# A change to a kernel

A Trainium2 kernel in raw Bass. Each change is traced through the code before it is run; then its result is given, and at the end why.

## The inputs

From the reference program:

~~~python
D_MODEL = 1024
BATCH = 1
SEQ = 256
DEPTH = 2
HEAD_DIM = 64
Q_BLOCK = 128
ROPE_THETA = 10000.0
NORM_EPS = 1e-6
A_HEADS = 8
A_KV_HEADS = 2
IDX_HEADS = 4
IDX_DIM = 64
DSA_TOPK = 256
B_HEADS = 8
B_KV_HEADS = 2
SWA_WINDOW = 128
C_HEADS = 8
C_KV_HEADS = 2
CMP_STRIDE = 16
CMP_LEN = 2 * CMP_STRIDE
CMP_HIDDEN = 128
SLC_BLOCK = 64
SLC_TOPN = 16
NSA_WINDOW = 512
D_HEADS = 8
Q_LORA = 256
KV_LORA = 128
NOPE_DIM = 64
ROPE_DIM = 32
V_DIM = 64
N_EVEN = (DEPTH + 1) // 2
N_ODD = DEPTH // 2
AB_SPLITS = (A_HEADS * HEAD_DIM, A_KV_HEADS * HEAD_DIM, A_KV_HEADS * HEAD_DIM, IDX_HEADS * IDX_DIM, IDX_DIM, IDX_HEADS, A_HEADS * HEAD_DIM, B_HEADS * HEAD_DIM, B_KV_HEADS * HEAD_DIM, B_KV_HEADS * HEAD_DIM, B_HEADS * HEAD_DIM)
AB_COLS = sum(AB_SPLITS)
AB_WIDTH = (A_HEADS + B_HEADS) * HEAD_DIM
CD_SPLITS = (C_HEADS * HEAD_DIM,) + (C_KV_HEADS * HEAD_DIM,) * 6 + (C_HEADS * 3, C_HEADS * HEAD_DIM, Q_LORA, KV_LORA, ROPE_DIM, D_HEADS * V_DIM)
DEPTH_2 = 1
N_MOD = 6
def setup_inputs(seed=0):
    out = dict(first_inputs(seed))
    for name, value in second_inputs(seed + 1).items():
        if name != "x":
            out[name + "_2"] = value
    return out
def setup_inputs(seed=0):
    import zlib
    import numpy as np
    out = dict(_drawn_inputs(seed))
    spreads = {}
    factors = {'a_qk_norm': 8.0,
     'a_kidx_norm': 3.982,
     'b_qk_norm': 8.0,
     'b_sinks': 64.0,
     'cd_norm': 4.69,
     'c_q_norm': 8.0,
     'c_k_norm': 8.0,
     'c_cmp_pe': 4.367,
     'd_q_lat_norm': 8.0,
     'd_kv_lat_norm': 7.853,
     'd_nope_norm': 8.0,
     'd_rope_norm': 8.0,
     'norm1_g_2': 40.739,
     'lambda_q1_2': 8.0,
     'lambda_k1_2': 8.0,
     'lambda_q2_2': 3.318,
     'lambda_k2_2': 8.0,
     'subln_g_2': 200.0,
     'pool_scale_2': 4.389,
     'norm2_g_2': 24.718,
     'b_router_group_2': 44.443,
     'b_router_expert_2': 48.363,
     'final_g_2': 25.505}
    for name, (base, spread) in spreads.items():
        noise = np.random.default_rng([zlib.crc32(name.encode()), seed]).standard_normal(out[name].shape)
        drawn = base * np.exp(spread * noise) if base else spread * noise
        out[name] = jnp.asarray(drawn.astype(out[name].dtype))
    for name, factor in factors.items():
        out[name] = (out[name] * factor).astype(out[name].dtype)
    return out
~~~

## The kernel

This version passes the check below. Parts that the changes do not touch are left out, as marked.

~~~python
import math
from contextlib import ExitStack
import numpy as np
import concourse.bass as bass
from concourse import mybir
P = 128
D = 1024
SEQ = 256
NT = SEQ // P
KD = D // P
HD = 64
NEG = -1.0e30
# ... lines 13 to 27 left out
AB_WIDTHS = [452, 384, 512, 512, 512, 512]
# ... lines 29 to 41 left out
AB, AB_N = columns(AB_ORDER)
# ... lines 43 to 58 left out
UNITS = ([("B", g, t) for t in range(NT) for g in range(2)] + [("A", g, t) for t in range(NT) for g in range(2)],
# ... lines 60 to 62 left out
ALL_UNITS = [u for part in UNITS for u in part]
U0 = [0, 8, 16, 20, 24]
def build(nc, x, ab_w, ab_out_w, cd_w, cmp_w1, cmp_w2, uq_w, ukv_w, cd_out_w, ada_w, ada_b, in_w, pool_mt, pool_w,
# ... lines 66 to 69 left out
    with ctx:
# ... lines 71 to 88 left out
        def upto(name, n):
            return sem(name), before_stage.get(name, 0) + n
        def sem(name):
            name = stage_of.get(name, name)
            if name not in made:
                made[name] = ctx.enter_context(nc.semaphore("s_" + name))
            return made[name]
        ring = [sb(f"ring{i}", [P, SLOT]) for i in range(SLOTS)]
        X = sb("X", [P, NT, D])
        hT = sb("hT", [P, KD, SEQ])
        Y = sb("Y", [P, NT, AB_N])
        MOD = sb("MOD", [P, 6, D])
        QT = sb("QT", [P, 16, SEQ])
        probs = sb("probs", [P, SLOT])
        PB = probs[:, 0:2048].rearrange("p (a n) -> p a n", a=2)
        PTB = probs[:, 2048:4096].rearrange("p (a b n) -> p a b n", a=2, b=2)
# ... lines 105 to 114 left out
        mx, nmx, sm, rc, sk = [soft[:, 96 * i:96 * i + 96] for i in range(5)]
        top8 = sb("top8", [P, 8])
        tmp = sb("tmp", [P, 512])
# ... lines 118 to 123 left out
        lam = sb("lam", [P, 8])
# ... lines 125 to 129 left out
        banks = ctx.enter_context(nc.psum_tensor("banks", [P, 8, 512], F32))
        bank = [banks[:, i, :] for i in range(8)]
# ... lines 132 to 140 left out
        def small(name, rows=P):
            a, n = SM[name]
            return SMB[0:rows, a:a + n]
        ident = const("ident")
# ... lines 145 to 151 left out
        hid, sig = [QT[:, 4 * i:4 * i + 4, :] for i in range(2)]
        def ada_acc(c):
            a = 512 * ((c + 1) % 2)
# ... lines 155 to 164 stand in the diff
        XG = part(0, 1024, KD)
        SIG = qt_flat[64:128, 2048:2304]
        HID = qt_flat[0:64, 2304:2560]
# ... lines 168 to 194 left out
        half, first = KD // 2 * AB_WIDTHS[0], rows(ab_w, KD)[:, :, 0:AB_WIDTHS[0]]
# ... lines 196 to 231 left out
        def weights(name):
            return ring[index[name] % SLOTS]
# ... lines 234 to 236 left out
        def arrived(eng, name):
            i = index[name]
            eng.wait_ge(*upto(f"slot{i % SLOTS}", level[i]))
# ... lines 240 to 244 left out
        def index_relu(t, odd):
            K = P * (t + 1)
# ... lines 247 to 255 left out
        def expert_landed(eng, e, s, i, j):
# ... lines 257 to 259 left out
            first = isinstance(e, int) and e == 0
# ... lines 261 to 304 left out
        up3_homes = [(0, 1, chunk0[:, :]), (1, 2, C[:, dead:dead + 1024]), (3, 1, Y[:, 1, 2048:2560]),
                     (4, 1, SMB[:, late:late + 512]), (5, 1, latent[:, 0:512]), (6, 1, soft[:, :]), (7, 1, tmp[:, :])]
        block = ctx.enter_context(nc.Block())
# ... lines 308 to 314 stand in the diff
                sp.dma_start(X[:, t, :], x[t * P:(t + 1) * P, :]).then_inc(sem(f"ld_x{t}"), 16)
            load_x(0)
            sp.dma_start(C[:, 0:P], consts[:, 0:P]).then_inc(sem("ld_id"), 16)
# ... lines 318 to 320 left out
            for i, (name, parts, _) in enumerate(chunks):
# ... lines 322 to 337 left out
                if name == "win0":
                    sp.wait_ge(*upto("pv", U0[3]))
# ... lines 340 to 356 left out
            for j in range(6):
                if j == 3:
                    sp.wait_ge(*upto("e1_xn", NT))
                    load_third_up(1)
                    sp.wait_ge(*upto("e_rope", NT))
                    load_fourth_up(up3_homes[0:2])
                if j == 4:
                    sp.wait_ge(*upto("pT", U0[4]))
                    sp.wait_ge(*upto("pv", U0[4]))
# ... lines 366 to 372 left out
                if j == 5:
                    sp.wait_ge(*upto("post", U0[4]))
# ... lines 375 to 472 left out
        def _(act):
# ... lines 474 to 485 left out
            def turned_rows(tag, t, col=None):
                act.wait_ge(*upto(tag + "_T", 2 * t + 1))
                ts = slice(t * P, (t + 1) * P)
                if col is None:
                    act.activation(hT[:, 0:4, ts], bank[4 + 2 * t][:, :].rearrange("p (k n) -> p k n", k=4), ACT.Copy)\
                       .then_inc(sem(tag + "_Ta"), 1)
                    return
                a = SM[col][0]
                for k in range(4):
                    ins = act.activation(hT[:, k, ts], bank[4 + 2 * t][:, k * P:(k + 1) * P], ACT.Copy,
                                         scale=SMB[:, a + k:a + k + 1])
                ins.then_inc(sem(tag + "_Ta"), 1)
            def evac_cols(tag, total, own=None):
                for c in range(-(-total // 512)):
                    n = min(512, total - 512 * c)
                    act.wait_ge(*upto(tag + "_mm", 2 * c + 1))
                    act.activation(Y[:, 0, 512 * c:512 * c + n], bank[(2 * c) % 4][:, 0:n], ACT.Copy)\
                       .then_inc(sem(tag + "_Pa"), 1)
                    if own is not None and c >= own:
                        act.wait_ge(*upto(tag + "_Pv", c))
                        act.wait_ge(*upto(tag + "_mm", 2 * c + 2))
                        act.activation(Y[:, 1, 512 * c:512 * c + n], bank[(2 * c + 1) % 4][:, 0:n], ACT.Copy)\
                           .then_inc(sem(tag + "_Pv"), 1)
                    yield c
            def squares_of_x(name, t, at=0):
                sumsq(X[:, t, :], st[:, at + t:at + t + 1], name + "_ss", Y[:, t, D:2 * D])
            exps = [0]
            def exp_unit(u):
                kind, g, t = ALL_UNITS[u]
                K = SEQ if (t or kind == "E") else P
                act.wait_ge(*upto("nmx", u + 1))
                if u >= 2:
                    act.wait_ge(*upto("pT", u - 1))
                scale = 96 ** -0.5 if kind == "D" else 0.125
                for h in range(4):
                    act.activation(PB[:, u % 2, h * K:(h + 1) * K], score_of(u, h), ACT.Exp,
                                   bias=nmx[:, 4 * u + h:4 * u + h + 1], scale=scale,
                                   accum_out=sm[:, 4 * u + h:4 * u + h + 1]).then_inc(sem("exp"), 1)
# ... lines 524 to 530 stand in the diff
                b = turned_bank(u)
                act.activation(PTB[:, u % 2, 0:nb, :], banks[:, b:b + nb, :], ACT.Copy).then_inc(sem("ptA"), 1)
            def attention(part, after=lambda u: None, early=lambda: None, second=lambda: None, turned=lambda u: None):
                lo, hi = U0[part], U0[part + 1]
                exp_unit(lo)
                early()
                exp_unit(lo + 1)
                second()
                for u in range(lo, hi):
                    evac_PT(u)
                    turned(u)
                    if u + 2 < hi:
                        exp_unit(u + 2)
                    after(u)
# ... lines 545 to 555 left out
            act.activation(cs[:, 1, :], small("c_col"), ACT.Silu).then_inc(sem("c_e"), 1)
            def take(tag, at, widths, c, t, b, how=ACT.Copy, scale=1.0):
                act.wait_ge(*upto(tag + "_mm", 2 * c + t + 1))
                act.activation(Y[:, t, at[c]:at[c] + widths[c]], bank[b][:, 0:widths[c]], how, scale=scale)\
                   .then_inc(sem(tag + ("_Pv" if t else "_Pa")), 1)
# ... lines 561 to 580 left out
            act.activation(QT[:, 10:12, :], bank[4][:, :], ACT.Copy).then_inc(sem("abi_Ta"), 1)
            act.wait_ge(*upto("abi_T", 2))
            act.activation(QT[:, 12, :], bank[5][:, 0:256], ACT.Copy).then_inc(sem("abi_Ta"), 1)
# ... lines 584 to 592 left out
            act.activation(QT[:, 8:10, :], bank[4][:, :], ACT.Copy).then_inc(sem("abB_Ta"), 1)
            for i in range(2):
                act.wait_ge(*upto("abB_T", 2 + i))
                act.activation(QT[:, 4 + 2 * i:6 + 2 * i, :], bank[5 + i][:, :], ACT.Copy).then_inc(sem("abB_Ta"), 1)
# ... lines 597 to 599 left out
            def turned_queries():
                for i in range(2):
                    act.wait_ge(*upto("abA_T", 1 + i))
                    act.activation(QT[:, 2 * i:2 * i + 2, :], bank[4 + 2 * i][:, :], ACT.Copy).then_inc(sem("abA_Ta"), 1)
# ... lines 604 to 632 left out
            act.activation(tmp[:, 0:128], bank[5][:, 0:128], ACT.Copy).then_inc(sem("cmp_c"), 1)
# ... lines 634 to 644 left out
            for half in range(2):
                act.wait_ge(*upto("ukv_mm", half + 1))
                b3 = bank[2 + half][:, :].rearrange("p (h d) -> p h d", h=4)
                act.activation(Dk[:, 0, :].rearrange("p (h d) -> p h d", h=8)[:, 4 * half:4 * half + 4, 0:64],
                               b3[:, :, 0:64], ACT.Copy).then_inc(sem("d_a"), 1)
                act.activation(Dv[:, 0, 256 * half:256 * half + 256].rearrange("p (h d) -> p h d", h=4),
                               b3[:, :, 64:128], ACT.Copy).then_inc(sem("d_a"), 1)
# ... lines 652 to 654 left out
            act.activation(Dq[0][:, 0:512], bank[7][:, :], ACT.Copy).then_inc(sem("d_a"), 1)
            act.wait_ge(*upto("uq_mm", 2))
            for t in range(NT):
                act.activation(Dq[t][:, 512:768], bank[2][:, 256 * t:256 * t + 256], ACT.Copy).then_inc(sem("d_a"), 1)
# ... lines 659 to 670 left out
            act.activation(QT[:, 4:6, :], bank[4][:, :], ACT.Copy).then_inc(sem("cdc_Ta"), 1)
            act.wait_ge(*upto("cdc_T", 3))
            act.activation(QT[:, 2:4, :], bank[7][:, :], ACT.Copy).then_inc(sem("cdc_Ta"), 1)
# ... lines 674 to 683 left out
            def turned_compressed():
                for t in range(NT):
                    act.wait_ge(*upto("c_T", t + 1))
                    act.activation(scrB[:, P * t:P * t + P], bank[4 + t][:, 0:P], ACT.Copy).then_inc(sem("c_Ta"), 1)
# ... lines 688 to 699 left out
            attention(2)
            for t in range(NT):
                turned_rows("cdm", t)
            act.wait_ge(*upto("lam", 2))
            act.activation(lam[:, 2:4], lam[:, 0:2], ACT.Exp).then_inc(sem("lam_e"), 1)
            for t in range(NT):
# ... lines 706 to 713 stand in the diff
            def heads_squared(t):
# ... lines 715 to 721 stand in the diff
            last_squares(0, 0)
            last_squares(1, 0)
            last_squares(0, 1)
# ... lines 725 to 737 left out
            def silu_gates(e, first=False):
                for c in range(FC):
# ... lines 740 to 742 left out
                    act.activation(sig[:, c, :], bank[c][:, 0:SEQ], ACT.Silu).then_inc(sem("hid_e"), 1)
            def take_tokens(q, half):
                act.wait_ge(*upto("g_x", 2 * q + half + 1))
                act.wait_ge(*upto("g_gu", 4 * q))
                act.activation(XG[:, 4 * half:4 * half + 4, :],
                               bank[3 * half][:, :].rearrange("p (k n) -> p k n", k=4), ACT.Copy).then_inc(sem("g_xc"), 1)
# ... lines 749 to 753 left out
            def take_hidden(e):
# ... lines 755 to 757 left out
                act.activation(HG, hidden_psum(e // 4)[:, 0:128], ACT.Copy).then_inc(sem("g_hc"), 1)
# ... lines 759 to 778 left out
        def _(v):
            count = {}
            def go(ins, name):
                ins.then_inc(sem(name), 1)
                count[name] = count.get(name, 0) + 1
            def link(ins, name="dve"):
                go(ins, name)
                v.wait_ge(*upto(name, count[name]))
# ... lines 787 to 795 left out
            def turned_rows(tag, t, col=None):
                v.wait_ge(*upto(tag + "_T", 2 * t + 2))
                dst = hT[:, 4:8, t * P:(t + 1) * P]
                src = bank[5 + 2 * t][:, :].rearrange("p (k n) -> p k n", k=4)
                if col is None:
                    go(v.tensor_copy(dst, src), tag + "_Tv")
                else:
                    a = SM[col][0]
                    go(v.tensor_tensor(dst, src, bc_dim(SMB[:, a + 4:a + 8], 4, P), ALU.mult), tag + "_Tv")
            def evac_cols(tag, total, cs_):
                for c in cs_:
                    n = min(512, total - 512 * c)
                    v.wait_ge(*upto(tag + "_mm", 2 * c + 2))
                    go(v.tensor_copy(Y[:, 1, 512 * c:512 * c + n], bank[(2 * c + 1) % 4][:, 0:n]), tag + "_Pv")
            def scale_x(name, t, rows_=None):
                v.wait_ge(*upto(name + "_ss", t + 1))
                means(1, 1.0 / D, a=t)
                rooted()
                if rows_ is None:
                    go(v.tensor_scalar(Y[:, t, 0:D], X[:, t, :], rs[:, t:t + 1], None, ALU.mult), name + "_xn")
                else:
                    go(v.scalar_tensor_tensor(out=Y[:, t, 0:D], in0=Y[:, t, 0:D], scalar=rs[:, t:t + 1],
                                              in1=MOD[:, rows_[1], :], op0=ALU.mult, op1=ALU.add), name + "_xn")
# ... lines 819 to 844 left out
            def heads(ap, n, d=HD):
                return ap.rearrange("p (h d) -> p h d", h=n)
            def bc_heads(ap, n, d=HD, rws=P):
                return ap.unsqueeze(1).to_broadcast([rws, n, d])
            def bc_dim(ap, n, d=HD, rws=P):
                return ap.unsqueeze(2).to_broadcast([rws, n, d])
# ... lines 851 to 862 left out
            def max_unit(u):
                kind, g, t = ALL_UNITS[u]
                K = SEQ if (t or kind == "E") else P
# ... lines 866 to 872 stand in the diff
                    s = small("sinks").rearrange("p (g r) -> p g r", g=2)[:, :, 2 * g:2 * g + 2]
                    m = mx[:, o].rearrange("p (g r) -> p g r", g=2)
                    link(v.tensor_scalar(mx[:, o], mx[:, o], scale, None, ALU.mult))
                    link(v.tensor_tensor(m, m, s, ALU.max))
                    link(v.tensor_tensor(sk[:, o].rearrange("p (g r) -> p g r", g=2), s, m, ALU.subtract))
                    go(v.tensor_scalar(nmx[:, o], mx[:, o], -1.0, None, ALU.mult), "nmx")
                else:
                    go(v.tensor_scalar(nmx[:, o], mx[:, o], -scale, None, ALU.mult), "nmx")
# ... lines 881 to 886 stand in the diff
                    link(v.tensor_tensor(sm[:, o], sm[:, o], sk[:, o], ALU.add))
                link(v.tensor_scalar(sm[:, o], sm[:, o], 1e-30, None, ALU.max))
                link(v.reciprocal(rc[:, o], sm[:, o]))
                if kind in "SW":
                    j = 1 if kind == "S" else 2
# ... lines 892 to 905 stand in the diff
                    link(v.tensor_tensor(z, z, tmp[:, 0:256], ALU.mult), "post")
                    return
                got = tmp[:, 0:256].rearrange("p (g n) -> p g n", g=2)
                def both(a):
                    return Y[:, t, a:a + 512].rearrange("p (g n) -> p g n", g=2)[:, :, 128 * g:128 * g + 128]
                if kind in "AB":
                    z = both(AB["za" if kind == "A" else "zb"])
                    link(v.tensor_tensor(z, z, got, ALU.mult), "post")
                elif kind == "S":
                    link(v.tensor_tensor(both(0), both(0), got, ALU.add), "post")
                else:
# ... lines 917 to 922 stand in the diff
                max_unit(lo + 1)
                early()
                for u in range(lo, hi):
                    if u + 2 < hi:
                        max_unit(u + 2)
                    if between is not None:
                        between(u)
                    post(u)
                    after(u)
            def weigh(c, ks=range(KD)):
                if ks[0] == 0:
                    arrived(v, f"ada{c}")
                    if c > 1:
                        v.wait_ge(*upto("ada_s", c - 1))
                w = weights(f"ada{c}")[:, :].rearrange("p (k n) -> p k n", k=KD)
                acc = ada_acc(c)
                for k in ks:
                    by = cs[:, 1, k:k + 1]
                    if k == 0:
                        ins = v.tensor_scalar(acc, w[:, k, :], by, None, ALU.mult)
                    else:
                        ins = v.scalar_tensor_tensor(out=acc, in0=w[:, k, :], scalar=by, in1=acc, op0=ALU.mult, op1=ALU.add)
                    link(ins, "ada_mm" if k == KD - 1 else "dve")
            def ada(c):
                v.wait_ge(*upto("ada_s", c + 1))
# ... lines 948 to 959 stand in the diff
                s0 = st[:, 24 * t:24 * t + 24]
                go(v.tensor_reduce(s0[:, 0:8], sq[:, :, 0:64], AX.X, ALU.add), "dve")
                link(v.tensor_reduce(s0[:, 8:16], sq[:, :, 64:96], AX.X, ALU.add))
                go(v.tensor_reduce(s0[:, 16:24], heads(Dsq[:, t, 768:1280], 8), AX.X, ALU.add), "dve")
                link(v.tensor_scalar(s0[:, 8:16], s0[:, 8:16], 2.0, None, ALU.mult))
                means(24, 1.0 / HD, a=24 * t)
            def latent_norm(t):
# ... lines 967 to 970 left out
                go(v.tensor_tensor(q3[:, :, 64:96], q3[:, :, 64:96], bc_dim(r0[:, 8:16], 8, 32), ALU.mult), "dve")
                v.wait_ge(*upto("dve", count["dve"]))
                link(v.tensor_tensor(k3[:, :, 0:64], k3[:, :, 0:64], bc_dim(r0[:, 16:24], 8), ALU.mult), "l_norm")
            def latent_rope(t):
                q3 = heads(Dq[t], 8)
                if t > 0:
                    v.wait_ge(*upto("d_scr", t))
# ... lines 978 to 998 stand in the diff
                means(1, 1.0 / D, a=60 + t)
                roots[0] += 1
                turned_rows("abx", t, "ab_col")
# ... lines 1002 to 1055 left out
            def index_sum(t):
                K, wi, work = P * (t + 1), Y[:, t, AB["wi"]:AB["wi"] + 4], index_scores(t)
# ... lines 1058 to 1065 left out
            def choose_keys(t):
                index_sum(t)
                K, work = P * (t + 1), index_scores(t)
# ... lines 1069 to 1269 left out
            def beside_second(n):
# ... lines 1271 to 1278 left out
                elif n == 6:
                    weigh(8, range(4, 8))
            add_and_norm("cdout", "e1", "e1x", rows_=(1, 0), beside=beside_second)
            link(v.tensor_scalar(MOD[:, 0, :], weights("rows")[:, D:2 * D], math.sqrt(D), None, ALU.mult), "final_row")
            weigh(9)
            evac_cols("win", 2048, range(1))
            ada(8)
# ... lines 1286 to 1312 stand in the diff
            go(v.memset(zerob[:, :], 0.0), "ones")
            go(v.memset(rt[:, :, 1, 4:8], REMOVED), "dve")
            link(v.memset(rt[:, :, 1, 8:24], -REMOVED))
# ... lines 1316 to 1364 left out
            def dense_experts():
# ... lines 1366 to 1379 left out
                with v.Fori(0, NE) as e:
                    for c in range(FC):
                        v.wait_ge(*upto("hid_e", e * FC + (c + 1)))
                        v.tensor_tensor(hid[:, c, :], sig[:, c, :], bank[c][:, SEQ:2 * SEQ], ALU.mult).then_inc(sem("hid"), 1)
# ... lines 1384 to 1432 left out
            with v.If(crowded == 0):
# ... lines 1434 to 1445 left out
                for t in range(NT):
# ... lines 1447 to 1450 left out
                    for c in range(2):
                        cols = slice(512 * c, 512 * c + 512)
                        v.scalar_tensor_tensor(out=X[:, t, cols], in0=bank[4 + 2 * t + c][:, :], scalar=rs[:, t:t + 1],
                                               in1=MOD[:, 0, cols], op0=ALU.mult, op1=ALU.mult).then_inc(sem("out"), 1)
# ... lines 1455 to 1470 left out
        def _(pe):
            def transposes(tag, srcs, before=lambda j: None):
                for j, pieces in enumerate(srcs):
                    before(j)
                    if j >= 4:
                        pe.wait_ge(*upto(tag + ("_Tv" if j % 2 else "_Ta"), (j - 4) // 2 + 1))
                    at = 0
                    for src in pieces:
                        n = 1
                        for s in src.shape[1:]:
                            n *= s
                        ins = pe.transpose(bank[4 + j % 4][0:n, at:at + P], src, ident)
                        at += P
                    ins.then_inc(sem(tag + "_T"), 1)
# ... lines 1485 to 1493 left out
            def project(tag, total, rows_ready, beside=lambda j: None):
                for c in range(-(-total // 512)):
# ... lines 1496 to 1499 left out
                    for t in range(NT):
# ... lines 1501 to 1504 left out
                        if j >= 4:
                            pe.wait_ge(*upto(tag + ("_Pv" if t else "_Pa"), c - 1))
# ... lines 1507 to 1511 left out
            def normed_rows(name, tag, chunk, meanwhile):
                def ready(t):
                    pe.wait_ge(*upto(name + "_xn", t + 1))
                    if t == 1:
                        pe.wait_ge(*upto("ada_v", chunk + 1))
                    turn_rows(tag, 0, t)
                    meanwhile(t)
                    rows_copied(tag, t)
                return ready
            def score_unit(u):
                kind, g, t = ALL_UNITS[u]
                K = SEQ if (t or kind == "E") else P
                if u >= 2:
                    pe.wait_ge(*upto("exp", 4 * (u - 1)))
# ... lines 1526 to 1551 left out
            def value(kind, g, h, kb):
                if kind in "AB":
                    a = AB["va" if kind == "A" else "vb"] + 64 * (h // 2)
                    return Y[:, kb, a:a + 128]
                if kind in "SW":
                    a = CD["vs" if kind == "S" else "vw"] + 64 * (h // 2)
                    return Y[:, kb, a:a + (64 if kind == "W" and h // 2 else 128)]
                if kind == "D":
                    a = 64 * (4 * g + h)
                    return Dv[:, kb, a:min(a + 128, 512)]
                a = 1024 + 128 * (2 * g + h % 2)
                return Y[:, kb, a:a + 128]
            def turn_unit(u):
# ... lines 1565 to 1573 stand in the diff
                                           PB[:, u % 2, h * K + kb * P:h * K + kb * P + P], ident)
                ins.then_inc(sem("pT"), 1)
            def unit_values(u):
                kind, g, t = ALL_UNITS[u]
                nb = 2 if (t or kind == "E") else 1
# ... lines 1579 to 1586 stand in the diff
                        ins = pe.matmul(value_bank(u)[:, P * h:P * h + v.shape[1]], PTB[:, u % 2, kb, h * P:(h + 1) * P], v,
                                        start=(kb == 0), stop=(kb == nb - 1))
                ins.then_inc(sem("pv"), 1)
            def attention(part, fill=lambda u: None, early=lambda: None, ahead=lambda: None):
                lo, hi = U0[part], U0[part + 1]
                score_unit(lo)
                score_unit(lo + 1)
                early()
                for u in range(lo, hi):
                    if u < hi - 1:
# ... lines 1597 to 1604 stand in the diff
                    if u == hi - 1:
                        ahead()
                    unit_values(u)
            def ada_sum(c):
                pe.wait_ge(*upto("ada_mm", c + 1))
                if c > 0:
                    pe.wait_ge(*upto("ada_v", c))
                pe.matmul(ada_bank(c)[:, :], share[:, :], ada_acc(c), start=True, stop=True).then_inc(sem("ada_s"), 1)
            def ada_sums(of, settled=0):
                def beside(j):
                    if j in of:
                        ada_sum(of[j])
                    if j == 2:
                        pe.wait_ge(*upto("ada_v", settled))
                return beside
            def project_piece(tag, widths, c, t, b, ks=range(KD)):
# ... lines 1621 to 1625 left out
                if ks[0] == 0:
                    if c > 0:
                        pe.wait_ge(*upto(tag + ("_Pv" if t else "_Pa"), c))
# ... lines 1629 to 1634 left out
            def tr(y0, n=128):
                return [Y[:, t, y0:y0 + n] for t in range(NT)]
# ... lines 1637 to 1668 left out
            for t in range(NT):
                K = P * (t + 1)
# ... lines 1671 to 1696 left out
            def first_outputs(t):
                pe.wait_ge(*upto("post", 6 + 2 * t))
# ... lines 1699 to 1740 left out
            pe.matmul(bank[6][:, 0:64], tmp[:, 0:128], const("fold"), start=True, stop=True).then_inc(sem("cmp_t"), 1)
# ... lines 1742 to 1755 left out
            pe.wait_ge(*upto("ada_v", 6))
# ... lines 1757 to 1766 left out
            latent_queries(bank[7][:, :], 0, slice(0, 512)).then_inc(sem("uq_mm"), 1)
            pe.wait_ge(*upto("d_a", 2))
            latent_queries(bank[2][:, 0:256], 0, slice(512, 768))
            latent_queries(bank[2][:, 256:512], 1, slice(512, 768)).then_inc(sem("uq_mm"), 1)
            pe.wait_ge(*upto("d_a", 4))
            latent_queries(bank[3][:, :], 1, slice(0, 512)).then_inc(sem("uq_mm"), 1)
# ... lines 1773 to 1794 left out
            def compressed():
                pe.wait_ge(*upto("vc_own", 1))
                for t in range(NT):
                    pe.wait_ge(*upto("c_exp", t + 1))
                    pe.transpose(bank[4 + t][:, 0:P], tmp[:, P * t:P * t + P], ident).then_inc(sem("c_T"), 1)
# ... lines 1800 to 1821 left out
            transposes("dq", [sum(heads96[2 * i:2 * i + 2], []) for i in range(8)],
                       lambda j: pe.wait_ge(*(upto("post", U0[2]) if j == 2 else upto("cdin_Pv", 6))) if j in (2, 3) else None)
            pe.wait_ge(*upto("dq_Ta", 4))
            pe.wait_ge(*upto("dq_Tv", 4))
            def second_outputs(t):
                pe.wait_ge(*upto("post", U0[2] + 2 * t + 2))
                turn_rows("cdm", CD["zc"], t)
            def second_ready(t):
                if t == 1:
                    second_outputs(1)
                    ada_sum(6)
# ... lines 1833 to 1867 stand in the diff
            def turn_last(t):
                pe.wait_ge(*upto("moe_xn", t + 1))
                for half in range(2):
                    for k in range(4):
                        ins = pe.transpose(bank[half][:, k * P:(k + 1) * P], Y[:, t, 4 * half + k:D:KD], ident)
# ... lines 1873 to 2104 left out
        for jt in range(NT):
# ... lines 2106 to 2151 left out
~~~

## The check

Each version is built for the chip and then run in the instruction-level simulator with its race detector on. The run must end, and the outputs must be finite and agree with the reference within bounds. A version can fail by a data race, a semaphore race, a deadlock, NaN or inf, wrong values, a read of memory that it has not written, or a refusal by the build. The simulator fills memory that was never written with NaN and refuses most reads of bytes that still belong to an earlier tile.

## Change 1, to the kernel above

~~~diff
--- before.py
+++ after.py
@@ -155,10 +155,16 @@
             return extra[:, a:a + 512]
         def ada_bank(c):
             return bank[3] if c in (1, 4, 5, 6, 8) else bank[7]
+        def score_bank(u):
+            return 2 * (u % 2) + (2 if u >= U0[3] else 0)
         def turned_bank(u):
+            if u >= U0[3]:
+                return 6
             return 2 * (u % 2) if u + 1 in U0 else 4
         def value_bank(u):
-            return bank[7] if u + 1 in (U0[1], U0[3], U0[4]) else bank[6]
+            if u >= U0[3]:
+                return bank[(7, 0, 7, 1)[u - U0[3]]]
+            return bank[7] if u + 1 in (U0[1], U0[3]) else bank[6]
         qt_flat = QT[:, :, :].rearrange("p a n -> p (a n)")
         def part(a, n, k=1):
             return qt_flat[:, a:a + n].rearrange("p (k n) -> p k n", k=k)
@@ -308,7 +314,7 @@
         def score_of(u, h):
             kind, g, t = ALL_UNITS[u]
             K = SEQ if (t or kind == "E") else P
-            return bank[2 * (u % 2) + h // 2][:, (h % 2) * K:(h % 2 + 1) * K]
+            return bank[score_bank(u) + h // 2][:, (h % 2) * K:(h % 2 + 1) * K]
         @block.sync
         def _(sp):
             def load_x(t):
@@ -524,7 +530,7 @@
                 if kind == "B":
                     act.activation(sk[:, 4 * u:4 * u + 4], sk[:, 4 * u:4 * u + 4], ACT.Exp).then_inc(sem("sinkexp"), 1)
             def evac_PT(u):
-                nb = 1 if ALL_UNITS[u][2] == 0 and ALL_UNITS[u][0] != "E" else 2
+                nb = 2 if ALL_UNITS[u][2] == 1 and ALL_UNITS[u][0] != "E" else 1
                 act.wait_ge(*upto("pT", u + 1))
                 if u >= 2:
                     act.wait_ge(*upto("pv", u - 1))
@@ -706,8 +712,9 @@
                 act.wait_ge(*upto("cdout_x", 3 + t))
                 squares_of_x("e1", t)
                 turned_rows("e1x", t)
-            for c in evac_cols("win", 2048):
-                pass
+            taken = evac_cols("win", 2048)
+            for c in range(3):
+                next(taken)
             for j in range(0, 4, 2):
                 act.wait_ge(*upto("eq_T", j + 1))
                 act.activation(QT[:, 2 * j:2 * j + 2, :], bank[4 + j % 4][:, :], ACT.Copy).then_inc(sem("eq_Ta"), 1)
@@ -715,7 +722,17 @@
                 act.wait_ge(*upto("post", U0[3] + 2 * t + 2))
                 act.activation(Y[:, t, 2048:2560], Y[:, t, 0:512], ACT.Square)\
                    .then_inc(sem("esub_sq"), 1)
-            attention(3, lambda u: heads_squared(0) if u == U0[3] + 2 else None)
+            e0 = U0[3]
+            exp_unit(e0)
+            exp_unit(e0 + 1)
+            next(taken)
+            evac_PT(e0)
+            evac_PT(e0 + 1)
+            exp_unit(e0 + 2)
+            exp_unit(e0 + 3)
+            evac_PT(e0 + 2)
+            evac_PT(e0 + 3)
+            heads_squared(0)
             turned_rows("em", 0)
             heads_squared(1)
             turned_rows("em", 1)
@@ -866,7 +883,7 @@
                 v.wait_ge(*upto("score", u + 1))
                 o = slice(4 * u, 4 * u + 4)
                 scale = 96 ** -0.5 if kind == "D" else 0.125
-                b = 2 * (u % 2)
+                b = score_bank(u)
                 link(v.tensor_reduce(mx[:, o].rearrange("p (g r) -> p g r", g=2),
                                      banks[:, b:b + 2, 0:2 * K].rearrange("p g (r k) -> p g r k", r=2), AX.X, ALU.max))
                 if kind == "B":
@@ -881,6 +898,11 @@
             def post(u):
                 kind, g, t = ALL_UNITS[u]
                 o = slice(4 * u, 4 * u + 4)
+                if kind == "E":
+                    v.wait_ge(*upto("pv", u + 1))
+                    link(v.tensor_tensor(heads(Y[:, t, 256 * g:256 * g + 256], 2, 128), heads(value_bank(u)[:, 0:256], 2, 128),
+                                         bc_dim(rc[:, 4 * u:4 * u + 2], 2, 128), ALU.mult), "post")
+                    return
                 v.wait_ge(*upto("exp", 4 * u + 4))
                 if kind == "B":
                     v.wait_ge(*upto("sinkexp", u + 1))
@@ -892,14 +914,7 @@
                     gt = gates[:, t, :].rearrange("p (g r j) -> p g r j", g=2, j=3)[:, :, 2 * g:2 * g + 2, j]
                     rg = rc[:, o].rearrange("p (g r) -> p g r", g=2)
                     link(v.tensor_tensor(rg, rg, gt, ALU.mult))
-                if kind == "E":
-                    link(v.tensor_scalar(rc[:, 4 * u + 2:4 * u + 4], rc[:, 4 * u + 2:4 * u + 4], lam[:, 5:6], None, ALU.mult))
                 v.wait_ge(*upto("pv", u + 1))
-                if kind == "E":
-                    link(v.tensor_tensor(heads(tmp[:, :], 4, 128), heads(value_bank(u)[:, :], 4, 128),
-                                         bc_dim(rc[:, o], 4, 128), ALU.mult))
-                    link(v.tensor_tensor(Y[:, t, 256 * g:256 * g + 256], tmp[:, 0:256], tmp[:, 256:512], ALU.add), "post")
-                    return
                 link(v.tensor_tensor(heads(tmp[:, 0:256], 4), heads(value_bank(u)[:, :], 4, 128)[:, :, 0:64], bc_dim(rc[:, o], 4), ALU.mult))
                 if kind == "D":
                     z = Y[:, t, CD["zd"] + 256 * g:CD["zd"] + 256 * g + 256]
@@ -917,6 +932,17 @@
                     link(v.tensor_tensor(both(0), both(0), got, ALU.add))
                     z = both(CD["zc"])
                     link(v.tensor_tensor(z, z, both(0), ALU.mult), "post")
+            def join_maps(u):
+                o, first, second = slice(4 * u, 4 * u + 4), slice(4 * u, 4 * u + 2), slice(4 * u + 2, 4 * u + 4)
+                v.wait_ge(*upto("exp", 4 * u + 4))
+                link(v.tensor_scalar(sm[:, o], sm[:, o], 1e-30, None, ALU.max))
+                link(v.reciprocal(rc[:, o], sm[:, o]))
+                link(v.scalar_tensor_tensor(out=mx[:, second], in0=rc[:, second], scalar=lam[:, 5:6], in1=sm[:, first],
+                                            op0=ALU.mult, op1=ALU.mult))
+                for h in range(2):
+                    p0, p1 = [PB[:, u % 2, 512 * i + 256 * h:512 * i + 256 * h + 256] for i in range(2)]
+                    go(v.scalar_tensor_tensor(out=p0, in0=p1, scalar=mx[:, 4 * u + 2 + h:4 * u + 3 + h], in1=p0,
+                                              op0=ALU.mult, op1=ALU.add), "joined")
             def attention(part, between=None, after=lambda u: None, early=lambda: None):
                 lo, hi = U0[part], U0[part + 1]
                 max_unit(lo)
@@ -948,12 +974,11 @@
                 v.wait_ge(*upto("ld_b", 16 if c < 7 else 32 if c < 10 else 48))
                 cols = mod_flat[:, 512 * c:512 * c + 512]
                 link(v.tensor_tensor(cols, cols, ada_bank(c)[:, :], ALU.add), "ada_v")
-            def expert_rows(u):
-                if u == U0[3] + 3:
-                    arrived(v, "pool")
-                    link(v.scalar_tensor_tensor(out=MOD[:, 4, :], in0=MOD[:, 4, :], scalar=1.0,
-                                                in1=weights("pool")[:, 2560:2560 + D], op0=ALU.add, op1=ALU.mult),
-                         "G_rows")
+            def expert_rows():
+                arrived(v, "pool")
+                link(v.scalar_tensor_tensor(out=MOD[:, 4, :], in0=MOD[:, 4, :], scalar=1.0,
+                                            in1=weights("pool")[:, 2560:2560 + D], op0=ALU.add, op1=ALU.mult),
+                     "G_rows")
             def latent_sums(t):
                 v.wait_ge(*upto("d_sq", 2 * t + 2))
                 sq = Dsq[:, t, 0:768].rearrange("p (h d) -> p h d", h=8)
@@ -978,21 +1003,18 @@
                 v.wait_ge(*upto("l_gain", 2 * t + 2))
                 rope(q3[:, :, 64:96], 8, tab("cos32", t, 32), tab("sin32", t, 32), 32,
                      heads(Drope[0], 8), heads(Drope[1], 8), "d_scr")
-            def heads_normed(t):
+            def heads_summed(t):
                 v.wait_ge(*upto("esub_sq", t + 1))
                 o = slice(4 * t, 4 * t + 4)
                 link(v.tensor_reduce(st[:, o], heads(Y[:, t, 2048:2560], 4, 128), AX.X, ALU.add))
                 means(4, 1.0 / 128, a=4 * t)
+            def heads_normed(t):
+                o = slice(4 * t, 4 * t + 4)
                 rooted()
                 link(v.tensor_scalar(rs[:, o], rs[:, o], 1.0 - LAMBDA_INIT, None, ALU.mult))
                 z = heads(Y[:, t, 0:512], 4, 128)
                 link(v.tensor_tensor(z, z, bc_dim(rs[:, o], 4, 128), ALU.mult))
                 link(v.tensor_tensor(z, z, bc_heads(small("subln"), 4, 128), ALU.mult), "esub")
-            def last_during(u):
-                if u == U0[3] + 2:
-                    heads_normed(0)
-                if u == U0[3] + 3:
-                    turned_rows("em", 0)
             v.wait_ge(*upto("ld_col", 16))
             for t in range(NT):
                 v.wait_ge(*upto("ab_ss", t + 1))
@@ -1286,27 +1308,46 @@
             weigh(10)
             evac_cols("win", 2048, range(1, 2))
             ada(9)
-            weigh(11)
             for t in range(NT):
                 v.wait_ge(*upto("win_Pa" if t == 0 else "win_Pv", 2))
                 rope(heads(Y[:, t, 0:1024], 16)[:, :, 0:16], 16, tab("cosE", t, 16), tab("sinE", t, 16), 16,
                      heads(scrA[:, 0:256], 16), heads(scrB[:, 0:256], 16), "e_rope")
                 v.wait_ge(*upto("e_rope", t + 1))
-            evac_cols("win", 2048, range(2, 3))
-            ada(10)
-            evac_cols("win", 2048, range(3, 4))
-            ada(11)
+            weigh(11)
             for j in range(1, 4, 2):
                 v.wait_ge(*upto("eq_T", j + 1))
                 go(v.tensor_copy(QT[:, 2 * j:2 * j + 2, :], bank[4 + j % 4][:, :]), "eq_Tv")
-            def pooled():
-                for g in range(4):
-                    v.wait_ge(*upto("pool_d", g + 1))
-                    go(v.tensor_copy(QT[:, 8 + g, :], bank[4 + g][:, 0:SEQ]), "pool_dv")
-                for t in range(NT):
-                    v.wait_ge(*upto("pool_y", t + 1))
-                    go(v.tensor_tensor(Y[:, t, 512:1024], bank[6 + t][:, :], small("pool_scale"), ALU.mult), "pool_yv")
-            attention(3, last_during, expert_rows, pooled)
+            evac_cols("win", 2048, range(2, 3))
+            ada(10)
+            def pool_means(g):
+                v.wait_ge(*upto("pool_d", g + 1))
+                go(v.tensor_copy(QT[:, 8 + g, :], bank[2 + g][:, 0:SEQ]), "pool_dv")
+            e0 = U0[3]
+            max_unit(e0)
+            max_unit(e0 + 1)
+            join_maps(e0)
+            join_maps(e0 + 1)
+            ada(11)
+            max_unit(e0 + 2)
+            max_unit(e0 + 3)
+            join_maps(e0 + 2)
+            join_maps(e0 + 3)
+            evac_cols("win", 2048, range(3, 4))
+            post(e0)
+            post(e0 + 1)
+            pool_means(0)
+            heads_summed(0)
+            for g in range(1, 4):
+                pool_means(g)
+            heads_normed(0)
+            post(e0 + 2)
+            for t in range(NT):
+                v.wait_ge(*upto("pool_y", t + 1))
+                go(v.tensor_tensor(Y[:, t, 512:1024], bank[2 + t][:, :], small("pool_scale"), ALU.mult), "pool_yv")
+            post(e0 + 3)
+            turned_rows("em", 0)
+            heads_summed(1)
+            expert_rows()
             heads_normed(1)
             turned_rows("em", 1)
             go(v.memset(ones, 1.0), "ones")
@@ -1565,9 +1606,19 @@
                 kind, g, t = ALL_UNITS[u]
                 nb = 2 if (t or kind == "E") else 1
                 K, b = nb * P, turned_bank(u)
-                pe.wait_ge(*upto("exp", 4 * u + 4))
-                if u > 0 and b == 4:
+                if kind == "E":
+                    pe.wait_ge(*upto("joined", 2 * (u - U0[3]) + 2))
+                else:
+                    pe.wait_ge(*upto("exp", 4 * u + 4))
+                if u > 0 and b != 2 * (u % 2):
                     pe.wait_ge(*upto("ptA", u))
+                if kind == "E":
+                    for h in range(2):
+                        for kb in range(2):
+                            a = 256 * h + P * kb
+                            ins = pe.transpose(bank[b][:, a:a + P], PB[:, u % 2, a:a + P], ident)
+                    ins.then_inc(sem("pT"), 1)
+                    return
                 for kb in range(nb):
                     for h in range(4):
                         ins = pe.transpose(bank[b + kb][:, h * P:(h + 1) * P],
@@ -1579,8 +1630,18 @@
                 pe.wait_ge(*upto("ptA", u + 1))
                 if u + 1 == U0[1]:
                     pe.wait_ge(*upto("ada_v", 1))
-                if u > 0:
-                    pe.wait_ge(*upto("post", u - 1 if u + 1 in (U0[1], U0[3], U0[4]) else u))
+                if kind == "E":
+                    pe.wait_ge(*upto("post", u - 1))
+                elif u > 0:
+                    pe.wait_ge(*upto("post", u - 1 if u + 1 in (U0[1], U0[3]) else u))
+                if kind == "E":
+                    for h in range(2):
+                        for kb in range(2):
+                            a = 256 * h + P * kb
+                            ins = pe.matmul(value_bank(u)[:, P * h:P * h + P], PTB[:, u % 2, 0, a:a + P], value(kind, g, h, kb),
+                                            start=(kb == 0), stop=(kb == 1))
+                    ins.then_inc(sem("pv"), 1)
+                    return
                 for h in range(4):
                     for kb in range(nb):
                         v = value(kind, g, h, kb)
@@ -1597,8 +1658,6 @@
                         turn_unit(u)
                     if u + 2 < hi:
                         score_unit(u + 2)
-                    if u == U0[3]:
-                        pe.wait_ge(*upto("pool_yv", 2))
                     fill(u)
                     if u == hi - 2:
                         turn_unit(hi - 1)
@@ -1833,35 +1892,80 @@
                 rows_copied("cdm", t)
             attention(2, ahead=lambda: second_outputs(0))
             project("cdout", D, second_ready, ada_sums({}, 7))
-            project("win", 2048, normed_rows("e1", "e1x", 7, lambda t: ada_sum(7 + t)), ada_sums({3: 9, 5: 10, 7: 11}, 9))
-            pe.wait_ge(*upto("e_rope", NT))
-            kinds = [tr(128 * j) for j in range(8)]
-            transposes("eq", [kinds[2 * i] + kinds[2 * i + 1] for i in range(4)],
-                       lambda j: pe.wait_ge(*upto("ada_v", 12)) if j == 3 else None)
-            def pooled():
+            win_ready = normed_rows("e1", "e1x", 7, lambda t: ada_sum(7 + t))
+            def project_win(c, t):
+                if c == 0:
+                    win_ready(t)
+                arrived(pe, f"win{c}")
+                if c == 2:
+                    pe.wait_ge(*upto("win_Pv" if t else "win_Pa", 1))
+                if c == 3:
+                    pe.wait_ge(*upto("win_Pv" if t else "win_Pa", 3))
+                w = weights(f"win{c}")[:, :].rearrange("p (k n) -> p k n", k=KD)
+                for k in range(KD):
+                    ins = pe.matmul(bank[(2 if c == 1 else 0) + t][:, :], hT[:, k, t * P:(t + 1) * P], w[:, k, :],
+                                    start=(k == 0), stop=(k == KD - 1))
+                ins.then_inc(sem("win_mm"), 1)
+            def pool_sums():
                 arrived(pe, "pool")
                 pool_c = weights("pool")
                 pmt = pool_c[:, 0:2048].rearrange("p (a n) -> p a n", a=8)
                 for g in range(4):
                     for jt in range(NT):
-                        ins = pe.matmul(bank[4 + g][:, 0:SEQ], Y[:, jt, 1536 + 128 * g:1664 + 128 * g], pmt[:, 4 * jt + g, :],
+                        ins = pe.matmul(bank[2 + g][:, 0:SEQ], Y[:, jt, 1536 + 128 * g:1664 + 128 * g], pmt[:, 4 * jt + g, :],
                                         start=(jt == 0), stop=(jt == NT - 1))
                     ins.then_inc(sem("pool_d"), 1)
+            def pool_outputs():
+                pool_c = weights("pool")
                 pe.wait_ge(*upto("pool_dv", 4))
                 for t in range(NT):
                     for g in range(4):
-                        ins = pe.matmul(bank[6 + t][:, 128 * g:128 * g + 128], QT[:, 8 + g, t * P:(t + 1) * P],
+                        ins = pe.matmul(bank[2 + t][:, 128 * g:128 * g + 128], QT[:, 8 + g, t * P:(t + 1) * P],
                                         pool_c[:, 2048 + 128 * g:2176 + 128 * g], start=True, stop=True)
                     ins.then_inc(sem("pool_y"), 1)
-            pe.wait_ge(*upto("win_Pa", 4))
-            pe.wait_ge(*upto("win_Pv", 4))
+            project_win(0, 0)
+            project_win(0, 1)
+            project_win(1, 0)
+            pe.wait_ge(*upto("ada_v", 9))
+            project_win(1, 1)
+            ada_sum(9)
+            project_win(2, 0)
+            pe.wait_ge(*upto("e_rope", NT))
+            kinds = [tr(128 * j) for j in range(8)]
+            transposes("eq", [kinds[2 * i] + kinds[2 * i + 1] for i in range(4)],
+                       lambda j: pe.wait_ge(*upto("ada_v", 10)) if j == 3 else None)
+            project_win(2, 1)
             pe.wait_ge(*upto("eq_Ta", 2))
             pe.wait_ge(*upto("eq_Tv", 2))
-            attention(3, early=pooled)
+            ada_sum(10)
+            e0 = U0[3]
+            pe.wait_ge(*upto("win_Pa", 2))
+            pe.wait_ge(*upto("win_Pv", 2))
+            score_unit(e0)
+            score_unit(e0 + 1)
+            project_win(3, 0)
+            ada_sum(11)
+            turn_unit(e0)
+            score_unit(e0 + 2)
+            turn_unit(e0 + 1)
+            score_unit(e0 + 3)
+            project_win(3, 1)
+            pe.wait_ge(*upto("win_Pa", 4))
+            pe.wait_ge(*upto("win_Pv", 3))
+            pe.wait_ge(*upto("ada_v", 12))
+            turn_unit(e0 + 2)
+            unit_values(e0)
+            unit_values(e0 + 1)
+            turn_unit(e0 + 3)
+            pe.wait_ge(*upto("win_Pv", 4))
+            pe.wait_ge(*upto("exp", 4 * (e0 + 4)))
+            pool_sums()
+            unit_values(e0 + 2)
+            pool_outputs()
+            unit_values(e0 + 3)
             def third_outputs(t):
-                if t == 1:
-                    pe.wait_ge(*upto("ada_v", 12))
                 pe.wait_ge(*upto("esub", t + 1))
+                pe.wait_ge(*upto("pool_yv", NT))
                 turn_rows("em", 0, t)
                 rows_copied("em", t)
             project("wout", D, third_outputs)
~~~

### Trace

1. Hunks in order.
- New `score_bank` (units 20..23 give 2, 4, 2, 4). `turned_bank` is 6 for E. `value_bank` gives banks 7, 0, 7, 1.
- `score_of` follows `score_bank`.
- `evac_PT` uses one bank for E.
- ACT: three steps of `taken`, then eq copies, `exp_unit(e0)`, `exp_unit(e0 + 1)`, `next(taken)`, then the evacuations and exps unrolled, `heads_squared(0)` last.
- DVE `max_unit` reads banks by `score_bank`. `post` has a short E path and the lam lines go. `join_maps` works on PB, mx, sm, rc and semaphore `joined`.
- `expert_rows` becomes a plain call. `heads_normed` is split into `heads_summed` and `heads_normed`; `last_during` goes.
- DVE tail is reordered: weigh(11), eq, win chunks 2 and 3, pool copies on banks 2..5.
- PE `turn_unit` and `unit_values` gain E paths; the `pool_yv` wait leaves `attention`.
- PE tail is unrolled with `project_win`, `pool_sums` and `pool_outputs`.

2. Units. `U0 = [0, 8, 16, 20, 24]`, so e0 = 20. Scores of 20 and 22 fill banks 2 and 3, those of 21 and 23 fill banks 4 and 5. Transposes use bank 6. Values use 7, 0, 7, 1.

3. Does the softmax join give the right mathematics? With K = 256, the maps h = 0, 1 lie at PB columns 0 and 256, and h = 2, 3 at 512 and 768. `p0, p1` are 256h and 512 + 256h. The factor is rc[second] * lam * sm[first], and `post` multiplies by rc[first]. The result is p0/s0 + lam * p1/s1, as before. Every operand is an SBUF tensor on VectorE and the scalars are [P, 1], which is legal. The `joined` count is 2 per unit and `turn_unit` waits for 2, 4, 6, 8. This closes.

4. Is PB safe? `exp_unit(22)` rewrites slot 0 after `upto("pT", u - 1)` = 21, which is the transpose of unit 20, itself after `joined` 2. Unit 23 waits for pT 22 likewise. The line `act.wait_ge(*upto("pT", u - 1))` closes it.

5. Ada banks. Chunk 8 uses bank 3; chunks 7, 9, 10, 11 use bank 7. PE waits `ada_v` 9 before `project_win(1, 1)` writes bank 3. The eq transpose j = 3 (bank 7) waits `ada_v` 10. `ada_sum(10)` follows `eq_Tv` 2. The values of unit 20 in bank 7 follow `ada_v` 12. On DVE, weigh(11) waits `ada_s` 10, which `ada_sum(9)` gives before anything that DVE still owes. Nothing cycles here.

6. Win projection banks. `project_win` writes `bank[(2 if c == 1 else 0) + t]`:
- c = 0: banks 0, 1.
- c = 1: banks 2, 3.
- c = 2: banks 0, 1.
- c = 3: banks 0, 1.
The readers are `evac_cols`, which no hunk touches. ACT reads `bank[(2 * c) % 4][:, 0:n]`: banks 0, 2, 0, 2. DVE reads `bank[(2 * c + 1) % 4][:, 0:n]`: banks 1, 3, 1, 3. Chunks 0, 1 and 2 agree. For c = 3 the writer uses banks 0 and 1 and the readers take banks 2 and 3. Does anything remap this? `bank = [banks[:, i, :] for i in range(8)]` is plain, and both `evac_cols` bodies are printed in full. The mismatch stands.

7. What is in bank 2 when ACT takes chunk 3? ACT runs `exp_unit(20)`, `exp_unit(21)`, then `next(taken)`, which waits only `win_mm` 7, from `project_win(3, 0)` into bank 0. It then copies bank 2, holding scores of unit 20 or 22, into `Y[:, 0, 1536:2048]`.

8. Is that read ordered against the next write of bank 2? The PE order after `project_win(3, 0)` is `ada_sum(11)`, `turn_unit(20)`, `score_unit(22)`. Their waits:
- `ada_sum(11)`: `ada_mm` 12 and `ada_v` 11, from DVE work before the joins.
- `turn_unit(20)`: `joined` 2 and `ptA` 20. `joined` 2 needs exp 84, unit 20's exps. `ptA` 20 belongs to unit 19.
- `score_unit(22)`: `pe.wait_ge(*upto("exp", 4 * (u - 1)))` = exp 84, again unit 20 only.
The ACT read comes after exp 88 in ACT's queue and signals `win_Pa` 4. PE waits `win_Pa` 4 only after `project_win(3, 1)`, later than `score_unit(22)`. Some of `score_unit` is left out, but it is shared by all kinds and the diff does not change it. So the PE write into banks 2 and 3 and the ACT read of bank 2 have no order in the printed lines. The Trainium skill's PSUM page says two engines on the same bank and quadrant at once raise a collision, and that guarding must be by bank. This is a race on bank 2.

9. The DVE side of chunk 3. `evac_cols("win", 2048, range(3, 4))` waits `win_mm` 8 and reads bank 3 after `join_maps(e0 + 3)`, so exp 96 has passed. PE's next write to bank 3 is in `pool_sums`, after `win_Pv` 4. That read is ordered, yet it takes the scores of unit 22, so the pool input would be wrong in any case.

10. Bank 0 also goes unread: `unit_values(21)` overwrites chunk 3's result after `win_Pa` 4, and `unit_values(23)` does so in bank 1 after `win_Pv` 4. These guards name the right semaphores, but the copies behind them read elsewhere.

11. Any deadlock before this? `evac_PT(22)` waits pv 21; PE issues `unit_values(20)` after `turn_unit(22)`, and it needs only ptA 21 and post 19. `turn_unit(23)` waits ptA 23, which then arrives. `unit_values(22)` waits post 21, which DVE gives after `win_Pv` 4; PE's `win_Pv` 4 wait comes from the same DVE order. `pool_dv` 4 precedes `post(22)`, and `pool_outputs` is issued before `unit_values(23)`. No cycle appears.

12. Tail. `third_outputs` waits `pool_yv` 2, which on DVE follows `post(22)`, so bank 7 is free for em. `esub` 2 follows `post(23)`, so bank 1 is free for wout. These close.

13. Weighing. Both faults come from chunk 3's bank mismatch. The ACT read of bank 2, unordered with the scores of unit 22, is met mid-run and the race detector should report it. Wrong pooled values would show only at the output comparison. The forecast is a data race on PSUM bank 2, with wrong values as the second choice.

Verdict before the run: it fails with a data race (chance of passing: 3 in 100).

### Result

The version failed with a data race.

~~~text
PsumBankConflict: PSUM bank conflict (core 0): Activation READ(banks) and the earlier PE WRITE(banks) both use PSUM bank 2, partitions 0-31, and nothing orders them: the earlier instruction is PE instruction #976 and engine Activation is only synchronized with PE instructions through #968.
Prior Instruction I-4368 :  PE Matmult out=[dt.float32@banks_set+1280:[[4096, 128], [1, 256]]] in=[dt.float32@QT_set+1280:[[4096, 64], [1, 256]], dt.float32@QT_set+384:[[4096, 64], [1, 128]]] start_tensor_calc=True stop_tensor_calc=True tile_size=(64, 128) tile_position=(0, 0) 
Current Instruction I-916 : ACT Activation wait:S[s_all_mm]>=39 out=[dt.float32@Y_set+1536:[[5768, 128], [1, 512]]] in=[dt.float32@banks_set+1024:[[4096, 128], [1, 512]], 0, 1, 0] func=ActivationFunctionType.Copy  update:S[s_all_Pa]++1
~~~

## Trying a fix

Steps 6 to 8 found it. The ACT read at offset 1024 is chunk 3's copy from bank 2. PE #976 writes offset 1280, the second score slot there, likely unit 22's, beyond #968. Both readers need `project_win`'s banks 0 and 1, since 2 and 3 hold scores.

~~~diff
--- before.py
+++ after.py
@@ -506,5 +506,6 @@
                     n = min(512, total - 512 * c)
                     act.wait_ge(*upto(tag + "_mm", 2 * c + 1))
-                    act.activation(Y[:, 0, 512 * c:512 * c + n], bank[(2 * c) % 4][:, 0:n], ACT.Copy)\
+                    b = 0 if (tag, c) == ("win", 3) else (2 * c) % 4
+                    act.activation(Y[:, 0, 512 * c:512 * c + n], bank[b][:, 0:n], ACT.Copy)\
                        .then_inc(sem(tag + "_Pa"), 1)
                     if own is not None and c >= own:
@@ -824,5 +825,6 @@
                     n = min(512, total - 512 * c)
                     v.wait_ge(*upto(tag + "_mm", 2 * c + 2))
-                    go(v.tensor_copy(Y[:, 1, 512 * c:512 * c + n], bank[(2 * c + 1) % 4][:, 0:n]), tag + "_Pv")
+                    b = 1 if (tag, c) == ("win", 3) else (2 * c + 1) % 4
+                    go(v.tensor_copy(Y[:, 1, 512 * c:512 * c + n], bank[b][:, 0:n]), tag + "_Pv")
             def scale_x(name, t, rows_=None):
                 v.wait_ge(*upto(name + "_ss", t + 1))
~~~

Chunk 3 is now read where it is written, after `win_mm` 7 and 8. The next writes of banks 0 and 1 are the values of units 21 and 23, behind `win_Pa` 4 and `win_Pv` 4. No count or space changes, and the other chunks and tags keep their banks. The remaining risk is a second fault in the reordered tail, in slot reuse or in the left-out loads and roots; the printed waits there close. Chance of passing: 83 in 100.

The patched version passed the check.

The pass confirms that both chunk 3 copies now read the banks `project_win` fills, so the patch cures the fault; the patched version was not run on a chip. It adds no wait and gives up no part of the change. The ACT and DVE edits were not run apart. The `own` branch of ACT's `evac_cols` still computes `bank[(2 * c + 1) % 4]`; "win" passes no `own`, so it is not met here, but it deserves the same mapping.

## Why change 1 failed

The deciding rule is order by PSUM bank: two engines that use one bank on the same 32-partition quadrant must be ordered by a wait, here ACT's copy and PE's scores of unit 22. It is in the message and in the Trainium skill's PSUM page, which makes an overlap a hardware error on chip. Before the change the copies stood at the same banks, and `win_Pa` 4 and `win_Pv` 4 were awaited before any E score. By the code, chunk 3 would be wrong on a chip anyway (not run).

The trace in hindsight. The forecast was right. Step 6 decided it by setting writer against reader for c = 3, and step 8 showed the missing order; both hold. Step 8 leaned on left-out lines of `score_unit`; the message settles that no wait there covers the copy. The second fault, the DVE copy in step 9, is gone in the patched version, which reads bank 1 for it. The pass also supports steps 3, 11 and 12, in the simulator.

To carry over. When a change moves a producer to other PSUM banks, work out the bank for every chunk on both sides, including shared copy helpers that the diff leaves alone. Then check that the next writer of the bank actually read is ordered after that read, by its own wait or by an earlier one. A wait alone would not have cured this change, since the copies would still have read scores.
